# A change to a kernel

A Trainium2 kernel in raw Bass for eight cores. Each change is traced through the code before it is run; then its result is given, and at the end why.

## The inputs

From the reference program:

~~~python
D_MODEL = 2048
BATCH = 4
SEQ = 2048
DEPTH = 1
DEC_BATCH = 128
DEC_SEQ = 4
PAST_LEN = 16384
PAGE_SIZE = 128
POOL_WINDOWS = (2, 4, 8, 16)
N_POOL_GROUPS = len(POOL_WINDOWS)
D_POOL = D_MODEL // 2
POOL_GROUP = D_POOL // N_POOL_GROUPS
POOL_BUF = max(POOL_WINDOWS) - 1
N_HEADS = 4
HEAD_QK = D_MODEL // (2 * N_HEADS)
HEAD_V = D_MODEL // N_HEADS
MLSTM_CHUNK = 64
D_FF = ((8 * D_MODEL // 3 + 255) // 256) * 256
PLE_DIM = 256
EPS = 1e-6
kernel_name = 'hybrid_pool_mlstm_decoder_step'
def setup_inputs(seed: int = 0) -> dict:
    key = jax.random.key(seed)
    ks = jax.random.split(key, 32)
    def nrm(k, shape, scale=1.0):
        return jax.random.normal(k, shape, jnp.float32) * scale
    H, K, V = N_HEADS, HEAD_QK, HEAD_V
    n_in = D_POOL + 2 * H * K + 2 * H * V + 2 * H + 2 * D_MODEL
    return {
        'x_prompt': nrm(ks[0], (BATCH, SEQ, D_MODEL)),
        'x_sample': nrm(ks[1], (DEC_BATCH, DEC_SEQ, D_MODEL)),
        'p_prompt': nrm(ks[2], (DEPTH, BATCH, SEQ, PLE_DIM)),
        'p_sample': nrm(ks[3], (DEPTH, DEC_BATCH, DEC_SEQ, PLE_DIM)),
        'state_pool': nrm(ks[4], (DEPTH, DEC_BATCH, POOL_BUF, D_POOL)),
        'state_C': nrm(ks[5], (DEPTH, DEC_BATCH, H, K, V), 0.5),
        'state_n': nrm(ks[6], (DEPTH, DEC_BATCH, H, K), 0.5),
        'state_m': nrm(ks[7], (DEPTH, DEC_BATCH, H)),
        'g_pre_mix': 1.0 + nrm(ks[8], (DEPTH, D_MODEL), 0.05),
        'w_in': nrm(ks[9], (DEPTH, D_MODEL, n_in), D_MODEL ** -0.5),
        'b_i': nrm(ks[10], (DEPTH, H), 0.1),
        'b_f': jnp.linspace(3.0, 6.0, H, dtype=jnp.float32)[None, :] + nrm(ks[11], (DEPTH, H), 0.1),
        'w_pool_grp': nrm(ks[12], (DEPTH, N_POOL_GROUPS, POOL_GROUP, POOL_GROUP), POOL_GROUP ** -0.5),
        's_pool': 1.0 + nrm(ks[13], (DEPTH, D_POOL), 0.1),
        'g_head': 1.0 + nrm(ks[14], (DEPTH, H, V), 0.05),
        'w_pa': nrm(ks[15], (DEPTH, D_POOL, D_MODEL), D_POOL ** -0.5),
        'w_pb': nrm(ks[16], (DEPTH, H * V, D_MODEL), (H * V) ** -0.5),
        'w_out': nrm(ks[17], (DEPTH, D_MODEL, D_MODEL), D_MODEL ** -0.5),
        'g_post_mix': 1.0 + nrm(ks[18], (DEPTH, D_MODEL), 0.05),
        'g_pre_ffn': 1.0 + nrm(ks[19], (DEPTH, D_MODEL), 0.05),
        'w_gate': nrm(ks[20], (DEPTH, D_MODEL, D_FF), D_MODEL ** -0.5),
        'w_up': nrm(ks[21], (DEPTH, D_MODEL, D_FF), D_MODEL ** -0.5),
        'w_down': nrm(ks[22], (DEPTH, D_FF, D_MODEL), D_FF ** -0.5),
        'g_post_ffn': 1.0 + nrm(ks[23], (DEPTH, D_MODEL), 0.05),
        'w_ple': nrm(ks[24], (DEPTH, PLE_DIM, D_MODEL), PLE_DIM ** -0.5),
        'w_ple_gate': nrm(ks[25], (DEPTH, D_MODEL, D_MODEL), D_MODEL ** -0.5),
    }
~~~

## The kernel

This version passes the check below. Parts that the changes do not touch are left out, as marked.

~~~python
import concourse.bass as bass
import concourse.mybir as mybir
import contextlib
import numpy as np
from concourse.bass_utils import run_bass_kernel_spmd
F32 = mybir.dt.float32
BF16 = mybir.dt.bfloat16
ALU = mybir.AluOpType
AF = mybir.ActivationFunctionType
AX = mybir.AxisListType
DM = 2048
NPFX = 1024
# ... lines 13 to 22 left out
CH = ((0, 352), (352, 368), (720, 368))
# ... lines 24 to 34 left out
    def up(self, name, *event, by=1):
        self.n[name] = self.n.get(name, 0) + by
        self.value_of[(name, *event)] = self.n[name]
        return self.sem(name), by
    def landed(self, name, *event):
        return self.up(name, *event, by=16)
    def at(self, name, *event):
        return self.sem(name), self.value_of.get((name, *event), 1)
# ... lines 43 to 71 left out
class Pace:
    def __init__(self, gen, rate):
        self.gen, self.rate, self.acc = gen, rate, 0.0
    def tick(self):
        self.acc += self.rate
        while self.acc >= 1.0:
            self.acc -= 1.0
            next(self.gen, None)
    def rest(self):
        for _ in self.gen:
            pass
def flat(t):
    return t.rearrange("p a b -> p (a b)")
# ... lines 85 to 104 left out
NEARLY = NW + 2
GU_SEQ = [(fc, c) for fcs in (range(NW), range(NW, NEARLY)) for c in range(2) for fc in fcs] \
    + [(fc, 2) for fc in (2, 3, 0, 1, 4, 5)] + [(fc, c) for fc in range(NEARLY, 44) for c in range(3)]
# ... lines 108 to 115 stand in the diff
PROJ_LAST = [3 * i + 2 if i < 4 else 12 + (i - 4) * 4 + 3 for i in range(12)]
PROJ_EVAC = [("proj_act" if j % 2 == 0 else "proj_dve", j) for j in range(12)]
for _i in range(4, 12):
# ... lines 119 to 136 left out
class Layout:
    def __init__(L, nc, big, ps):
# ... lines 139 to 142 left out
        L.ps = ps
        L.x = din("x", [NPFX + T, DM])
        L.xT_in = din("xT", [48, 128, 368])
        L.pT_in = din("pT", [3, 128, 736])
        L.posh = din("posh", [1, HALO])
        L.spoolT = din("spoolT", [4, 128, 2 * NSEQ * 20])
        L.sC = din("sC", [NSEQ, 4, 256, 512])
        L.snT = din("snT", [4, 128, 32])
        L.smT = din("smT", [1, 64])
        L.smP = din("smP", [4, NSEQ])
        L.cst = din("cst", [128, NCONST])
        L.ghT_in = din("ghT", [128, 16])
        L.g_head = din("g_head", [1, 2048])
        L.wig_t = din("wig_t", [128, 128])
        L.wk_t = din("wk_t", [4, 128, 4096])
        L.wq_t = din("wq_t", [8, 128, 2048])
        L.wv_t = din("wv_t", [16, 128, 2048])
        L.wo_t = din("wo_t", [4, 128, 8192])
        L.wu_t = din("wu_t", [8, 128, 2048])
        L.wpool_t = din("wpool_t", [128, 2048])
        L.wmg_t = din("wmg_t", [16, 128, 7168])
        L.wout_t = din("wout_t", [16, 128, 2048])
        L.wgu_t = din("wgu_t", [44, 128, 4096])
        L.wdn_t = din("wdn_t", [16, 128, 5632])
        L.wpg_t = din("wpg_t", [16, 128, 2304])
        L.y_out = dout("y", [48, 128, 368])
        L.poolP = dout("poolP", [128, 120])
        L.CP = dout("CP", [4, 256, 512])
        L.nP = dout("nP", [128, 8])
        L.mP = dout("mP", [1, 4])
        L.poolS = dout("poolS", [4, 128, 480])
        L.CS = dout("CS", [NSEQ, 4, 256, 512])
        L.nS = dout("nS", [4, 128, 32])
        L.mS = dout("mS", [4, NSEQ])
        L.x1s = nc.dram_tensor("x1s", [3, 128, 16 * 368], F32).ap()
        L.fsc = nc.dram_tensor("fsc", [128, DN_KEPT * 368], F32).ap()
        A = L.A = Arena(big, SBUF_BYTES)
        B = Bump(A, 0, SBUF_BYTES)
        L.csb = B.alloc([128, NCONST], F32)
# ... lines 182 to 185 left out
        L.identF, L.tri, L.triS, L.onesS = take(128), take(128), take(64, 64), take(64, 64)
        L.selE, L.selT = take(17, 64), take(64, 16)
        L.gT, L.spT, L.bibc, L.bfbc = take(16), take(8), take(4), take(4)
        L.g1T, L.g2T, L.g3T = take(16), take(16), take(16)
        L.sel = L.selE[:, 0:16]
        L.identB = B.alloc([128, 128], BF16)
        L.onesF = B.alloc([128, 128], F32)
        L.onesB = B.alloc([128, 128], BF16)
        L.ghT = B.alloc([128, 16], F32)
        L.kts = B.alloc([64, 4, 256], BF16)
        L.vts2 = B.alloc([128, 4, 512], BF16)
        L.vts = L.vts2[0:64]
        L.mhalf = B.alloc([128, 1], F32)
        L.gst = B.alloc([128, 17, 16], F32)
        L.dmbS = B.alloc([64, 4], F32)
        L.bLS = B.alloc([64, 4], F32)
        L.mxrow = B.alloc([1, 64], F32)
        L.bLrow = B.alloc([1, 64], F32)
        L.mrun = B.alloc([1, 4], F32)
        L.emf = B.alloc([128, 4], F32)
        L.scr = B.alloc([128, 96], F32)
        L.ssz = B.alloc([128, 64], F32)
        L.wg = B.alloc([128, 16, 8], BF16)
        L.nZ = B.alloc([128, 4, 2], F32)
        L.emR = B.alloc([128, 64], F32)
        L.decR = B.alloc([128, 64], F32)
        L.dec_t = B.alloc([4, 64], F32)
        L.wkS = B.alloc([64, 4], F32)
        L.mnew_sm = B.alloc([16, 4], F32)
        L.mprevT = B.alloc([4, 16], F32)
        L.BD = B.alloc([4, 4, 16], F32)
        L.icnt = B.alloc([128, 4, HALO], F32)
        L.hT = B.alloc([128, 16, HALO + T], BF16)
        o_R1 = L.o_R1 = B.p
        L.bmT = B.alloc([128, 16, T], BF16)
        L.HnM = A.view(o_R1 + 1536, [128, 16, 8, 128], BF16)
        o_R3 = B.p
        L.kT = B.alloc([128, 8, T], BF16)
        L.aT = L.kT
        o_R2 = B.p
        L.wo_ = [B.alloc([128, 16, 512], BF16) for _ in range(2)]
        L.wkq = [A.view(o_R2 + i * 8192, [128, 16, 256], BF16) for i in range(4)]
        o_R4 = B.p
        L.qT = B.alloc([128, 2, 2, T], BF16)
        L.vtok = B.alloc([128, 9, 1024], BF16)
# ... lines 231 to 235 left out
        L.xbuf = [xst[XBUF[i]] for i in range(17)]
        PB = Bump(A, o_R5, o_END)
        L.hTP = PB.alloc([128, 16, NPFX], BF16)
        L.kP = PB.alloc([128, 8, 1024], BF16)
        L.xbf = [A.view(o_R3 + i * 4096, [128, DM], BF16) for i in range(2)]
        L.xjk = A.view(o_R3 + 8192, [128, DM], BF16)
        L.gbuf = A.view(o_R4 + 24576, [128, 9, 32], F32)
        L.pgst = A.view(o_R4 + 24576 + 1152, [128, 8, 4], F32)
        L.psT = [ps[:, i * 1024:(i + 1) * 1024].bitcast(BF16).rearrange("p (a b) -> p a b", a=16) for i in range(2)]
        LB = Bump(A, o_R5, o_END)
        L.Zst = LB.alloc([128, 2, 1024], F32)
        L.Zbf = LB.alloc([128, 2, 1024], BF16)
        L.nbf = LB.alloc([128, 2, 2], BF16)
        o_samp = LB.p
        L.Cb = [LB.alloc([128, 2, 2, 512], BF16) for _ in range(3)]
        L.qe = [LB.alloc([128, 2, 64], BF16) for _ in range(2)]
        L.qn = [LB.alloc([128, 2, 64], F32) for _ in range(2)]
        L.sgo_s = [LB.alloc([128, 4, 64], F32) for _ in range(2)]
        L.Sp_s = [LB.alloc([64, 64], BF16) for _ in range(2)]
        L.ebR = [LB.alloc([128, 64], F32) for _ in range(2)]
        L.ebD = LB.alloc([64, 64], F32)
        L.wkm = LB.alloc([64, 16], F32)
        L.wkmb = [LB.alloc([64, 16], BF16) for _ in range(2)]
        L.nsT = [LB.alloc([128, 2, 16], F32) for _ in range(2)]
        L.hN = LB.alloc([128, 4, 64], F32)
        L.hQ = LB.alloc([128, 4, 64], F32)
        L.dnR = LB.alloc([128, 64], F32)
        L.rsR = LB.alloc([128, 64], F32)
        o_samp_end = LB.p
        L.so = [LB.alloc([128, 512], F32) for _ in range(2)]
        L.bmb = [LB.alloc([128, 512], BF16) for _ in range(3)]
        L.Sp = [LB.alloc([128, 128], BF16) for _ in range(3)]
# ... lines 268 to 355 left out
    def bank(L, i, n=512):
        return L.ps[:, i * 512: i * 512 + n]
# ... lines 358 to 363 left out
def pe_program(pe, L, S):
# ... lines 365 to 536 left out
    def sample_units(v):
# ... lines 538 to 546 left out
        for k in range(2):
            s_ = 2 * s2 + k
# ... lines 549 to 735 left out
    nu = 0
    def free_u(nu):
        if nu < 2:
            pe.wait_ge(*at("step_act", 1, "so", 14 + nu))
        elif nu == 2:
            pe.wait_ge(*at("step_dve", 1, "bm", 15))
        elif nu == 3:
            pe.wait_ge(*at("step_act", 1, "bmT", 15))
        elif nu >= 4:
            pe.wait_ge(*at("pool_act", "bank", nu - 4))
    def mix(g, banks, nu):
        for c in (2 * g, 2 * g + 1):
            for t0, n in CH:
                if g:
                    free_u(nu)
                elif nu >= 4:
                    pe.wait_ge(*at("pool_act", "mix 0", nu - 4))
                b_ = bank(banks[nu % 4], n)
# ... lines 754 to 758 left out
                ins.then_inc(*up("pool_pe", "bank" if g else "mix 0", nu))
                nu += 1
        return nu
    side.rate = 0.6
    for k, c in enumerate(U_ORDER):
        pe.wait_ge(*at(U_IN[k % 5], "u", k))
        for t0 in (0, 368, 736):
            free_u(nu)
            for kc in range(16):
                ins = pe.matmul(bank(ub[nu % 4], 368), L.wur[k % 5][:, kc, :], L.hT[:, kc, t0:t0 + 368],
                                start=kc == 0, stop=kc == 15)
            ins.then_inc(*up("pool_pe", "bank", nu))
            if nu == 1:
                to_features(1, 15)
            nu += 1
            side.tick()
        if c % 2 == 1 and k >= 3:
            if k == 3:
                pe.wait_ge(*at("wpl"))
            nu = mix(c // 2 + 1, ub, nu)
    side.rest()
    it = 0
    for c in range(16):
        w = L.wmg[c % 2]
# ... lines 783 to 797 stand in the diff
                ins = pe.matmul(pgb, w[:, 16 + kc, :], L.hT[:, kc, HALO + t0:HALO + t0 + n], start=kc == 0, stop=kc == 15)
            ins.then_inc(*up("merge_pe", "gb", it))
            if it == 0:
                mix(0, (4, 5, 6, 7), 0)
            if it >= 2:
                pe.wait_ge(*at("merge_dve", "ya", it - 2))
            for kc in range(16):
                ins = pe.matmul(pyb, w[:, 40 + kc, :], L.bmT[:, kc, t0:t0 + n], start=kc == 0, stop=kc == 15)
            ins.then_inc(*up("merge_pe", "yb", it))
            if it == 0:
                pe.wait_ge(*at("pool_act", "mix 0", 5))
            for kc in range(8):
                ins = pe.matmul(pya, w[:, 32 + kc, :], L.aT[:, kc, t0:t0 + n], start=kc == 0, stop=kc == 7)
            ins.then_inc(*up("merge_pe", "ya", it))
# ... lines 812 to 818 left out
    def norm2(c, pb):
        column_sums(c, "acc2", L.acc2[:, 0, 0:CH[c][1]], pb)
    for c in range(3):
        t0, n = CH[c]
        for q in range(8):
            m = c * 8 + q
            bb = (0, 2, 6)[m % 3]
            if q == 1 and c > 1:
                norm2(c - 2, 5)
            if q == 0:
                pe.wait_ge(*at("merge_dve", "mg", 45 + c))
            if m == 0:
                pe.wait_ge(*at("merge_act", "b", 46))
            if m in (1, 2):
                pe.wait_ge(*at("merge_dve", "ya", 45 + m))
            if m >= 3:
                pe.wait_ge(*at("out_act", "y", m - 3))
            pe.wait_ge(*at("wout%d" % q))
            for j in range(2):
                for kc in range(16):
                    ins = pe.matmul(bank(bb + j, n), L.wot[2 * q + j][:, kc, :], L.mgT[:, kc, t0:t0 + n], start=kc == 0, stop=kc == 15)
# ... lines 840 to 842 left out
    def state_updates():
        yield
        for u in range(64):
            pe.wait_ge(*at("state_dve", "kw", u))
            if u >= 1:
                pe.wait_ge(*at("state_dve", "C", u - 1))
            for dc in range(2):
                ins = pe.matmul(bank(6 + dc), L.kwm[u % 3][:, dc * 128:(dc + 1) * 128], L.vts2[:, u // 16, :], start=True, stop=True)
# ... lines 851 to 853 left out
    for it, (fc, c) in enumerate(GU_SEQ):
        w = L.wgu[gu_slot(fc)]
        t0, n = CH[c]
        bb = (it % 3) * 2
# ... lines 858 to 866 left out
        for half in range(2):
            for kc in range(16):
                if it == GU_FIRST[c] and half == 0 and kc % 2 == 0:
                    pe.wait_ge(*at("out_act", "h2T", c, kc // 2))
                ins = pe.matmul(bank(bb + half, n), w[:, 16 * half + kc, :], L.h2T[c][:, kc, :], start=kc == 0, stop=kc == 15)
# ... lines 872 to 879 left out
        if it >= 12:
            if it == 12:
                pe.wait_ge(*at("out_dve", "rs2", 2))
            side.tick()
    side.rest()
    def norm3(c):
        n = CH[c][1]
        pe.wait_ge(*at("down_dve", "acc", DN_LAST[c]))
        if c == 0:
            pe.wait_ge(*at("state_dve", "C", 63))
        else:
            pe.wait_ge(*at("down_dve", "rs3", c - 1))
        pe.matmul(bank(6, n), L.onesF, L.acc3[c][:, 0:n], start=True, stop=True).then_inc(*up("down_pe", "acc3", c))
    for it, (b, c) in enumerate(DN_SEQ):
# ... lines 894 to 896 left out
        if c == 0:
            pe.wait_ge(*at("wdn%d" % (b % 4), b))
# ... lines 899 to 905 stand in the diff
    for it, (b, c) in enumerate(PL_SEQ):
        t0, n = CH[c]
        bb = (it % 3) * 2
        pg, pp = bank(bb, n), bank(bb + 1, n)
# ... lines 910 to 916 left out
        else:
            pe.wait_ge(*at("ple_dve", "e", it - 3))
# ... lines 919 to 927 left out
def act_program(act, L, S):
# ... lines 929 to 1092 left out
    def prompt(pair, side):
        bps = bank(3)[:, 256:512].bitcast(BF16).rearrange("p (a b) -> p a b", b=128)
        act.wait_ge(*at("proj_dve", pair, 43))
        act.copy(flat(L.Zbf), flat(L.Zst)).then_inc(*up("step_act", pair, "Zbf", -1))
        def sigmoid_o(i):
            act.wait_ge(*at("step_pe", pair, "o", i))
            if i >= 2:
                act.wait_ge(*at("step_dve", pair, "bm", i - 2))
            act.activation(L.so[i % 2], bank(i % 2), AF.Sigmoid).then_inc(*up("step_act", pair, "so", i))
        def norm_and_state(i):
# ... lines 1103 to 1105 left out
            act.wait_ge(*at("step_dve", pair, "d4", i))
            if i >= 3:
                act.wait_ge(*at("step_pe", pair, "bmT", i - 3))
# ... lines 1109 to 1111 left out
            if tt < 7:
                act.wait_ge(*at("step_dve", pair, "Z", i))
                act.copy(L.Zbf[:, hp, :], L.Zst[:, hp, :]).then_inc(*up("step_act", pair, "Zbf", i))
        def to_features(i):
            tt, hp = STEPS[i]
            h = pair * 2 + hp
            act.wait_ge(*at("step_pe", pair, "bmT", i))
            if pair == 0 and i == 0:
                act.wait_ge(*at("pair_dve", "H moved"))
            act.copy(L.bmT[:, h * 4:(h + 1) * 4, tt * 128:(tt + 1) * 128], bps).then_inc(*up("step_act", pair, "bmT", i))
        sigmoid_o(0)
        for i in range(16):
# ... lines 1124 to 1126 left out
            side.tick()
# ... lines 1128 to 1139 left out
    nu = 0
    def mix(g, banks, nu):
        for c in (2 * g, 2 * g + 1):
            for t0, n in CH:
                act.wait_ge(*at("pool_pe", "bank" if g else "mix 0", nu))
                act.mul(L.aT[:, c, t0:t0 + n], bank(banks[nu % 4], n), L.spT[:, c:c + 1]).then_inc(
                    *up("pool_act", "bank" if g else "mix 0", nu))
                nu += 1
        return nu
    side.rate = 0.6
    for k, c in enumerate(U_ORDER):
        for t0 in (0, 368, 736):
            act.wait_ge(*at("pool_pe", "bank", nu))
# ... lines 1153 to 1155 left out
            act.copy(L.uT[(c // 2) % 2][:, c % 2, t0:t0 + 368], bank(ub[nu % 4], 368)).then_inc(*up("pool_act", "bank", nu))
            nu += 1
            side.tick()
        if c % 2 == 1 and k >= 3:
            nu = mix(c // 2 + 1, ub, nu)
    side.rest()
    it = 0
    for c in range(16):
        for t0, n in ((0, 512), (512, 512), (1024, 64)):
            bb = (it % 2) * 4
            if it == 0:
                mix(0, (4, 5, 6, 7), 0)
            act.wait_ge(*at("merge_pe", "ga", it))
            if it == 0:
# ... lines 1170 to 1176 stand in the diff
    def rsqrt(dst, which, c):
        act.wait_ge(*at("out_dve", which, c))
# ... lines 1179 to 1181 left out
    def residual(c, q):
        t0, n = CH[c]
        place = X1_AT[c * 8 + q]
        xv = L.x1b[place][:, :, 0:n]
        act.wait_ge(*at("out_dve", "x1", c, q))
        if q == 0:
            if c > 0:
                act.wait_ge(*at("out_pe", "acc2", c - 1))
            act.activation(L.acc2[:, :, 0:n], xv, AF.Square).then_inc(*up("out_act", "sq2", c, q))
        else:
            if q >= 3:
                act.wait_ge(*at("out_dve", "acc2", c, q - 2))
            act.activation(L.sqb[q % 2][:, :, 0:n], xv, AF.Square).then_inc(*up("out_act", "sq2", c, q))
        act.dma_start(out=L.x1s[c][:, 2 * q * n:(2 * q + 2) * n].rearrange("p (a n) -> p a n", a=2), in_=xv).then_inc(
            *landed(X1_OUT[c * 8 + q], c, q))
        if (c, q) == (2, 0):
            act.wait_ge(*at("x1s late", 1, 7))
        for j in range(2):
            k = 2 * q + j
            ins = act.mul(L.h2T[c][:, k, :], xv[:, j, :], L.g2T[:, k:k + 1])
        ins.then_inc(*up("out_act", "h2T", c, q))
    for c in range(3):
        n = CH[c][1]
        for q in range(8):
            m = c * 8 + q
            bb = (0, 2, 6)[m % 3]
            pv = L.ps[:, bb * 512:(bb + 2) * 512].rearrange("p (a b) -> p a b", a=2)[:, :, 0:n]
            if c > 0:
                if q == 0:
                    rsqrt(L.rs1[:, 0:CH[c - 1][1]], "rs1", c - 1)
                else:
                    if q == 1 and c > 1:
                        rsqrt(L.rs2[c - 2][:, 0:CH[c - 2][1]], "rs2", c - 2)
                    residual(c - 1, q - 1)
                    if q == 7:
                        residual(c - 1, 7)
# ... lines 1218 to 1229 left out
    for it, (fc, c) in enumerate(GU_SEQ):
# ... lines 1231 to 1234 left out
        if it == 11:
            rsqrt(L.rs2[2][:, 0:CH[2][1]], "rs2", 2)
# ... lines 1237 to 1246 stand in the diff
        act.activation(dst, dst, AF.Ln).then_inc(*up("down_act", "ln", c))
        act.wait_ge(*at("down_act", "ln", c))
        act.activation(dst, dst, AF.Exp, scale=-0.5).then_inc(*up("down_act", "rs3", c))
    def features(c, b):
        act.wait_ge(*at("down_dve", "x2", c, b))
        act.copy(L.x2T[c][:, b, :], L.x2c[c][:, b, :]).then_inc(*up("down_act", "x2T", c, b))
    for it, (b, c) in enumerate(DN_SEQ):
        n = CH[c][1]
        pb = bank(it % 6, n)
        if c > 0 and b >= 12:
            if b == 12:
                rsqrt3(c - 1)
            for k in DN_POST[b - 12]:
# ... lines 1260 to 1267 left out
        else:
            if it >= 5:
                act.wait_ge(*at("down_dve", "acc", it - 2))
# ... lines 1271 to 1281 left out
    todo = iter(range(16))
    for it, (b, c) in enumerate(PL_SEQ):
# ... lines 1284 to 1297 stand in the diff
    dve.memset(L.onesF, 1.0).then_inc(*up("front_dve", "onesF"))
    dve.memset(L.mhalf, -0.5).then_inc(*up("front_dve", "mhalf"))
# ... lines 1300 to 1302 left out
    dve.memset(flat(L.gst), 0.0).then_inc(*up("front_dve", "zeros"))
    dve.memset(flat(L.vts2[64:128]), 0.0).then_inc(*up("front_dve", "vts zero"))
# ... lines 1305 to 1325 left out
    def gates(s0):
# ... lines 1327 to 1334 left out
        dve.tensor_tensor(v3(0), G[:, :, 4:8], bc(L.bfbc), ALU.add).then_inc(*up("gate_dve", s0, "zf"))
        dve.wait_ge(*at("gate_act", s0, "sp"))
        dve.tensor_scalar(g(3), g(2), -1.0, None, ALU.mult).then_inc(*up("gate_dve", s0, "lf"))
        dve.tensor_tensor(v3(4), G[:, :, 0:4], bc(L.bibc), ALU.add).then_inc(*up("gate_dve", s0, "ig"))
# ... lines 1339 to 1344 left out
        if s0:
            dve.tensor_tensor(g(6), g(5), g(7), ALU.add).then_inc(*up("gate_dve", s0, "dl"))
        else:
            dve.tensor_tensor(g(6), g(5), g(7), ALU.add).then_inc(*up("gate_dve", s0, "dl own"))
            dve.memset(sfx[:, 28:32], 0.0).then_inc(*up("gate_dve", "after", 7))
            for t_ in range(6, -1, -1):
                dve.wait_ge(*at("gate_dve", "after", t_ + 1))
                dve.tensor_tensor(sfx[:, t_ * 4:t_ * 4 + 4], sfx[:, t_ * 4 + 4:t_ * 4 + 8], g(7)[:, t_ * 4 + 4:t_ * 4 + 8],
                                  ALU.add).then_inc(*up("gate_dve", "after", t_))
            dve.wait_ge(*at("gate_dve", "after", 0))
            dve.tensor_tensor(g(6), g(6), sfx, ALU.add).then_inc(*up("gate_dve", s0, "dl"))
# ... lines 1356 to 1363 left out
    def gates_sample():
# ... lines 1365 to 1367 left out
        dve.tensor_tensor(zf, gps[0:64, 4:8], L.bfbc[0:64], ALU.add).then_inc(*up("gate_dve", 16, "zf"))
        dve.wait_ge(*at("gate_act", 16, "sp"))
        dve.tensor_scalar(lf, sp, -1.0, None, ALU.mult).then_inc(*up("gate_dve", 16, "lf"))
        dve.tensor_tensor(ig, gps[0:64, 0:4], L.bibc[0:64], ALU.add).then_inc(*up("gate_dve", 16, "ig"))
# ... lines 1372 to 1574 left out
    def prompt(pair, side):
# ... lines 1576 to 1579 left out
        dve.tensor_copy(L.nbf, L.nZ[:, pair * 2:pair * 2 + 2, :]).then_inc(*up("step_dve", pair, "nbf", -1))
# ... lines 1581 to 1590 left out
        def chunk(i):
# ... lines 1592 to 1596 left out
            dve.tensor_scalar(d3, D, L.gst[:, slot, 8 + h:9 + h], None, ALU.max).then_inc(*up("step_dve", pair, "d3", i))
            dve.wait_ge(*at("step_dve", pair, "d3", i))
            dve.scalar_tensor_tensor(d3, D, -1.0, d3, ALU.mult, ALU.max).then_inc(*up("step_dve", pair, "d3b", i))
            dve.wait_ge(*at("step_dve", pair, "d3b", i))
            dve.reciprocal(d4, d3).then_inc(*up("step_dve", pair, "d4", i))
            dve.scalar_tensor_tensor(L.nZ[:, h, :], L.nZ[:, h, :], dec, un, ALU.mult, ALU.add).then_inc(
                *up("step_dve", pair, "nZ", i))
            dve.wait_ge(*at("step_pe", pair, "kv", i))
            dve.wait_ge(*at("step_act", pair, "Zbf", i - 2 if i >= 2 else -1))
            Z = L.Zst[:, hp, :]
            dve.scalar_tensor_tensor(Z, Z, dec, L.ps[:, 5 * 512:7 * 512], ALU.mult, ALU.add).then_inc(
                *up("step_dve", pair, "Z", i))
            if tt < 7:
                dve.wait_ge(*at("step_dve", pair, "nZ", i))
                dve.tensor_copy(L.nbf[:, hp, :], L.nZ[:, h, :]).then_inc(*up("step_dve", pair, "nbf", i))
            else:
                dve.wait_ge(*at("step_dve", pair, "Z", i))
                dve.wait_ge(*at("gate_act", "emf"))
                dve.tensor_scalar(Z, Z, L.emf[:, h:h + 1], None, ALU.mult).then_inc(*up("step_dve", pair, "C out", hp))
                dve.tensor_scalar(L.nZ[:, h, :], L.nZ[:, h, :], L.emf[:, h:h + 1], None, ALU.mult).then_inc(
                    *up("step_dve", pair, "n out", hp))
        scores(0)
        scores(1)
        for i in range(16):
# ... lines 1621 to 1625 left out
            dve.scalar_tensor_tensor(L.bmb[i % 3], N, col(i, 4), L.so[i % 2], ALU.mult, ALU.mult).then_inc(
                *up("step_dve", pair, "bm", i))
            side.tick()
    dve.wait_ge(*at("posh"))
    for g in range(3, -1, -1):
        dve.tensor_scalar(L.icnt[:, g, :], L.icnt[:, 0, :], 1.0, float(WINDOW[g]), ALU.add, ALU.min).then_inc(
# ... lines 1632 to 1644 left out
    prompt(1, side)
    dve.wait_ge(*at("pool_dve", "cnt", 0))
    def window_means(k, c):
# ... lines 1648 to 1653 stand in the diff
        dve.tensor_copy(e[:, j, :, 15:19], u[:, HALO + NM:HALO + T].rearrange("p (s j) -> p s j", j=4)).then_inc(
            *up("pool_dve", "ext", c))
        cur, step, bi = u[:, 0:HALO + NM], 1, 0
        while step < w:
            nxt = L.sab[bi]
            if step > 1:
                dve.wait_ge(*at("pool_dve", "sum", c, step // 2))
# ... lines 1661 to 1666 stand in the diff
        dve.wait_ge(*at("pool_dve", "head", c))
        if k >= 4:
            dve.wait_ge(*at("pool_pe", "bank", MIX_LAST[g + 2]))
# ... lines 1670 to 1673 left out
        while step < w:
# ... lines 1675 to 1677 left out
            dve.tensor_tensor(nxt[:, :, step:19], cur[:, :, step:19], cur[:, :, 0:19 - step], ALU.add).then_inc(
                *up("pool_dve", "esum", c, step))
            cur, step, bi = nxt, step * 2, bi ^ 1
        dve.wait_ge(*at("pool_dve", "esum", c, w // 2))
        dve.scalar_tensor_tensor(z[:, NM:T].rearrange("p (s j) -> p s j", j=4), cur[:, :, 15:19], 1.0 / w, e[:, j, :, 15:19],
# ... lines 1683 to 1690 stand in the diff
    for c in range(16):
        for t0, n in ((0, 512), (512, 512), (1024, 64)):
            bb = (it % 2) * 4
            sa, sb = L.sga[(it + 1) % 2][:, 0:n], L.sgb[(it + 1) % 2][:, 0:n]
            dve.wait_ge(*at("merge_pe", "yb", it))
# ... lines 1696 to 1702 stand in the diff
            dve.wait_ge(*at("merge_dve", "ya", it))
            dve.tensor_tensor(L.mgT[:, c, t0:t0 + n], sa, sb, ALU.add).then_inc(*up("merge_dve", "mg", it))
            it += 1
    def add1(c, q):
# ... lines 1707 to 1711 left out
        dve.tensor_tensor(a1, a1, L.sqa[:, :, 0:n], ALU.add).then_inc(*up("out_dve", "acc1", c, q))
    def add2(c, q):
        n = CH[c][1]
        a2 = L.acc2[:, :, 0:n]
        dve.wait_ge(*at("out_act", "sq2", c, q))
        if q >= 2:
            dve.wait_ge(*at("out_dve", "acc2", c, q - 1))
        dve.tensor_tensor(a2, a2, L.sqb[q % 2][:, :, 0:n], ALU.add).then_inc(*up("out_dve", "acc2", c, q))
    def fold(which, acc, c):
        n = CH[c][1]
        dve.wait_ge(*at("out_dve", which, c, 7))
        dve.tensor_tensor(acc[:, 0, 0:n], acc[:, 0, 0:n], acc[:, 1, 0:n], ALU.add).then_inc(*up("out_dve", which, c))
    def mean_eps(dst, which, sums, c, pb):
        n = CH[c][1]
        dve.wait_ge(*at("out_pe", sums, c))
        dve.tensor_scalar(dst[:, 0:n], bank(pb, n), 1.0 / DM, EPS, ALU.mult, ALU.add).then_inc(*up("out_dve", which, c))
    def residual(c, q):
        n = CH[c][1]
        m = c * 8 + q
        y, xv = L.yp[m % NYP][:, :, 0:n], L.x1b[X1_AT[m]][:, :, 0:n]
        dve.wait_ge(*at("out_act", "y", m))
        if q == 0:
            dve.wait_ge(*at("out_act", "rs1", c))
        for j in range(2):
            k = 2 * q + j
            ins = dve.scalar_tensor_tensor(y[:, j, :], y[:, j, :], L.g1T[:, k:k + 1], L.rs1[:, 0:n], ALU.mult, ALU.mult)
        ins.then_inc(*up("out_dve", "y", c, q))
        dve.wait_ge(*at("out_dve", "y", c, q))
        dve.wait_ge(*(at("xp late", 1, 7) if X1_AT[m] >= 3 else at(X1_IN[m], c, q)))
        dve.tensor_tensor(xv, y, xv, ALU.add).then_inc(*up("out_dve", "x1", c, q))
    for c in range(3):
        for q in range(8):
            if c > 0:
                if q == 0:
                    if c == 2:
                        add1(1, 7)
                    fold("acc1", L.acc1, c - 1)
                    if c == 2:
                        add2(0, 7)
                        fold("acc2", L.acc2, 0)
                    mean_eps(L.rs1, "rs1", "acc1", c - 1, 4)
                else:
                    if q == 1 and c > 1:
                        mean_eps(L.rs2[c - 2], "rs2", "acc2", c - 2, 5)
                    residual(c - 1, q - 1)
# ... lines 1757 to 1760 left out
                    if q == 7:
                        residual(c - 1, 7)
                        add2(c - 1, 6)
            elif q >= 1:
                add1(0, q)
    def state_updates():
# ... lines 1767 to 1776 left out
        for u in range(64):
            cf = flat(L.Cs[u % 3])
            dve.wait_ge(*at("state_pe", u))
            dve.wait_ge(*at("Cs%d" % (u % 3), "in", u))
            dve.scalar_tensor_tensor(cf, cf, L.decR[:, u:u + 1], L.ps[:, 6 * 512:8 * 512], ALU.mult, ALU.add).then_inc(
                *up("state_dve", "C", u))
# ... lines 1783 to 1785 left out
    def keys(u):
        h, s_ = u // 16, u % 16
        if u >= 3:
            dve.wait_ge(*at("state_pe", u - 3))
        dve.tensor_scalar(L.kwm[u % 3][0:64], L.kts[:, h, :], L.wkm4[:, h, s_:s_ + 1], None, ALU.mult).then_inc(*up("state_dve", "kw", u))
    side = Pace(state_updates(), 66.0 / 118)
    for it, (fc, c) in enumerate(GU_SEQ):
        n = CH[c][1]
        bb = (it % 3) * 2
        if it == 0:
            add1(2, 7)
            fold("acc1", L.acc1, 2)
            add2(1, 7)
            fold("acc2", L.acc2, 1)
        if it == 1:
            mean_eps(L.rs1, "rs1", "acc1", 2, 6)
            mean_eps(L.rs2[1], "rs2", "acc2", 1, 7)
        if it == 11:
            mean_eps(L.rs2[2], "rs2", "acc2", 2, 7)
        s_, u_, r_ = L.sil[it % 2][:, 0:n], L.usc[:, 0:n], L.rs2[c][:, 0:n]
# ... lines 1806 to 1810 left out
        dve.tensor_tensor(s_, bank(bb, n), r_, ALU.mult).then_inc(*up("gu_dve", "gate", it))
        dve.wait_ge(*at("gu_pe", 1, it))
        dve.tensor_tensor(u_, bank(bb + 1, n), r_, ALU.mult).then_inc(*up("gu_dve", "up", it))
        dve.wait_ge(*at("gu_dve", "up", it))
        dve.wait_ge(*at("gu_act", it))
        if it == 12:
            for q in range(5, 8):
# ... lines 1818 to 1832 stand in the diff
    def mean_eps3(c):
        n = CH[c][1]
        dve.wait_ge(*at("down_pe", "acc3", c))
        if c > 0:
            dve.wait_ge(*at("down_dve", "f", c - 1, 15))
        dve.tensor_scalar(L.rs3[:, 0:n], bank(6, n), 1.0 / DM, EPS, ALU.mult, ALU.add).then_inc(*up("down_dve", "rs3", c))
    def residual3(c, b):
        n = CH[c][1]
        f_, x_ = L.fh[c][b], L.x2c[c][:, b, :]
# ... lines 1842 to 1849 left out
        if b % 4 == 0:
            dve.wait_ge(*at("x2c%d" % (b // 4), c))
        dve.scalar_tensor_tensor(f_, f_, L.g3T[:, b:b + 1], L.rs3[:, 0:n], ALU.mult, ALU.mult).then_inc(*up("down_dve", "f", c, b))
        dve.wait_ge(*at("down_dve", "f", c, b))
        dve.tensor_tensor(x_, x_, f_, ALU.add).then_inc(*up("down_dve", "x2", c, b))
    for it, (b, c) in enumerate(DN_SEQ):
        n = CH[c][1]
        if c > 0 and b >= 12:
            if b == 12:
                mean_eps3(c - 1)
            for k in DN_POST[b - 12]:
                residual3(c - 1, k)
        if b > 0:
# ... lines 1863 to 1866 left out
            else:
                dve.wait_ge(*at("down_dve", "acc", DN_SEQ.index((b - 1, c))))
            dve.tensor_tensor(a3, a3, L.sq3[it % 2][:, 0:n], ALU.add).then_inc(*up("down_dve", "acc", it))
    mean_eps3(2)
# ... lines 1871 to 1887 stand in the diff
        pool.dma_start(out=L.xbuf[i], in_=L.x[i * 128:(i + 1) * 128, :]).then_inc(*landed(X_IN[i], i))
    def key_load(q):
        pool.dma_start(out=flat(L.wkq[q]), in_=L.wk_t[q]).then_inc(*landed("wk%d" % q, 0))
    def prepare(i):
# ... lines 1892 to 1896 left out
        pool.tensor_scalar(t1, L.ssz[0:n, i:i + 1], 1.0 / DM, EPS, ALU.mult, ALU.add).then_inc(*up("front_pool", "ms", i))
# ... lines 1898 to 1903 left out
    pool.dma_start(out=flat(L.wg), in_=L.wig_t).then_inc(*landed("wig"))
# ... lines 1905 to 1913 left out
    def ring_load(pair, i):
        s = i % L.nring[pair]
        pool.dma_start(out=flat(L.ring_of[pair][s]), in_=L.q_or_v(pair, i)).then_inc(*landed("ring%d" % s, pair, i))
    def wo_load(pair, k):
# ... lines 1918 to 1923 left out
        pool.dma_start(out=flat(L.wo_[hp][:, part * 8:(part + 1) * 8, :]), in_=L.wo_t[h][:, part * 4096:(part + 1) * 4096]).then_inc(
            *landed("wo%d%d" % (hp, part), h))
    def state_load(v):
# ... lines 1927 to 1929 left out
        for k in range(2):
            pool.dma_start(out=L.Cb[v % 3][:, k], in_=L.sC[2 * s2 + k, h].rearrange("(dc p) e -> p dc e", p=128)).then_inc(
                *landed("Cb%d" % (v % 3), v))
    def samples(pair):
        for h in (pair * 2, pair * 2 + 1):
# ... lines 1935 to 1937 left out
            sg = L.sgo_s[h % 2]
            pool.tensor_tensor(sg, sg, L.ghT[:, h * 4:h * 4 + 4].unsqueeze(2).broadcast_to([128, 4, 64]), ALU.mult).then_inc(
# ... lines 1940 to 1949 left out
    def projections(pair, pre, side):
        nr = L.nring[pair]
        for i in range(pre, nr):
            if pair == 0 and i == 0:
                pool.wait_ge(*at("front_pe", "nZ"))
                pool.wait_ge(*at("front_dve", "halo"))
            if pair == 1:
                pool.wait_ge(*(at("step_pe", 0, "kv", 15), at("step_act", 0, "bmT", 15))[i - 4])
# ... lines 1958 to 2043 left out
    def out_load(b):
        pool.dma_start(out=flat(L.wot[b]), in_=L.wout_t[b]).then_inc(*landed("wout%d" % (b // 2)))
# ... lines 2046 to 2049 left out
    pool.dma_start(out=flat(L.wmg[1]), in_=L.wmg_t[1]).then_inc(*landed("wmg1", 1))
    for c in range(16):
        if c + 2 < 16:
            pool.wait_ge(*at("merge_pe", "ya", 3 * c + 2))
            pool.dma_start(out=flat(L.wmg[c % 2]), in_=L.wmg_t[c + 2]).then_inc(*landed("wmg%d" % (c % 2), c + 2))
        if c == 4:
            pool.wait_ge(*at("sample_dve", 3, "bmT"))
            for k in range(2):
                pool.wait_ge(*at("ns%d" % k, "out", 2 + k))
                pool.wait_ge(*at("CP%d" % k, 1))
        if 4 <= c < 13:
            out_load(c - 4)
        if c == 14:
            pool.wait_ge(*at("merge_pe", "ya", 44))
            for b in range(9, 12):
                out_load(b)
    pool.wait_ge(*at("merge_pe", "ya", 47))
    for b in range(12, 15):
        out_load(b)
    pool.wait_ge(*at("merge_dve", "mg", 47))
    out_load(15)
    def gu_load(fc):
        for k in range(4):
            part = slice(k * 1024, k * 1024 + 1024)
            pool.dma_start(out=flat(L.wgu[gu_slot(fc)])[:, part], in_=L.wgu_t[fc][:, part]).then_inc(
# ... lines 2075 to 2082 left out
    def down_load(b):
        for k in range(4):
            part = slice(k * 1408, k * 1408 + 1408)
            pool.dma_start(out=flat(L.wdt[b % 4])[:, part], in_=L.wdn_t[b][:, part]).then_inc(*landed("wdn%d" % (b % 4), b))
# ... lines 2087 to 2098 left out
    def ple_load(b):
        for k in range(2):
            part = slice(k * 1152, k * 1152 + 1152)
            pool.dma_start(out=flat(L.wpt[b % 6])[:, part], in_=L.wpg_t[b][:, part]).then_inc(*landed("wpt%d" % (b % 6), b))
    for it, (b, c) in enumerate(DN_SEQ):
# ... lines 2104 to 2106 left out
        if c == 2 and 12 <= b < 15:
            i, n = b - 12, CH[b - 12][1]
            pool.wait_ge(*at("down_pe", "f", it))
            ple_load(2 * i)
            ple_load(2 * i + 1)
# ... lines 2112 to 2117 stand in the diff
def sp_program(sp, L, S):
    at, landed = S.at, S.landed
    def x_load(i):
# ... lines 2121 to 2125 left out
    sp.dma_start(out=flat(L.icnt)[:, 0:HALO], in_=L.posh.partition_broadcast(128).rearrange("p a b -> p (a b)")).then_inc(
# ... lines 2127 to 2137 left out
    def samples(pair):
        for h in (pair * 2, pair * 2 + 1):
# ... lines 2140 to 2144 left out
            sp.dma_start(out=flat(L.nsT[hp]), in_=L.snT[h]).then_inc(*landed("ns%d" % hp, "in", h))
            yield
            yield
        for h in (pair * 2, pair * 2 + 1):
            for _ in range(8):
                yield
            sp.wait_ge(*at("sample_dve", h, "n new"))
# ... lines 2152 to 2157 stand in the diff
            "p a b -> p (a b)")).then_inc(*landed("gh", pair))
# ... lines 2159 to 2168 stand in the diff
    side.rate = 12.0 / 42
    for _ in range(44):
        side.tick()
# ... lines 2172 to 2179 stand in the diff
        if c % 2 == 0:
            if g == 3:
                sp.wait_ge(*at("step_pe", 1, "kv", 15))
                sp.wait_ge(*at("sample_dve", 3, "qn"))
            if g < 2:
# ... lines 2185 to 2190 stand in the diff
            sp.wait_ge(*at("pool_pool", "psst", c))
            sp.dma_start(out=L.poolS[g], in_=flat(L.psst)).then_inc(*landed("poolS", g))
    side.rest()
    sp.dma_start(out=L.poolP, in_=flat(L.ppst)).then_inc(*landed("poolP"))
    def x1_load(m):
        c, q, place, last = m // 8, m % 8, X1_AT[m], X1_LAST[m]
        if m == 0:
            sp.wait_ge(*at("merge_pe", "ya", 47))
# ... lines 2199 to 2204 left out
    def state_in(u):
        sp.dma_start(out=L.Cs[u % 3], in_=L.sC[u % 16, u // 16].rearrange("(dc p) e -> p dc e", p=128)).then_inc(
            *landed("Cs%d" % (u % 3), "in", u))
    def state_updates():
# ... lines 2209 to 2212 left out
        for u in range(64):
            sp.wait_ge(*at("state_dve", "C", u))
            sp.dma_start(out=L.CS[u % 16, u // 16].rearrange("(dc p) e -> p dc e", p=128), in_=L.Cs[u % 3]).then_inc(
# ... lines 2216 to 2221 left out
    for it in range(len(GU_SEQ)):
        if 1 <= it < 6:
            x1_load(18 + it)
        if it >= 12:
            side.tick()
    side.rest()
    def f_back(k):
        b0, b1 = FBACK[k]
        n = CH[2][1]
        for b in range(b0, b1):
            sp.wait_ge(*at("fst%d" % (b % 3), b))
        if k == 0:
            sp.wait_ge(*at("Cs2", "out", 62))
        if k == 3:
            sp.wait_ge(*at("down_dve", "x2", 1, 11))
        if k == 4:
            sp.wait_ge(*at("down_dve", "x2", 1, 14))
        sp.dma_start(out=L.fback[k], in_=L.fsc[:, b0 * n:b1 * n]).then_inc(*landed("fback%d" % k))
    def x2_loads(c):
# ... lines 2241 to 2246 stand in the diff
                sp.wait_ge(*at("down_dve", "x2", c - 1, 4 * q))
            sp.dma_start(out=flat(L.x2c[c][:, 4 * q:4 * q + 4, :]), in_=L.x1s[c][:, 4 * q * n:(4 * q + 4) * n]).then_inc(
                *landed("x2c%d" % q, c))
    f_back(0)
    x2_loads(0)
    f_back(1)
# ... lines 2253 to 2263 stand in the diff
        sp.wait_ge(*at("ns%d" % k, "out", 2 + k))
        sp.wait_ge(*at("CP%d" % k, 1))
# ... lines 2266 to 2418 left out
~~~

## The check

Each version is built for the chip and then run in the instruction-level simulator with its race detector on. The run must end, and the outputs must be finite and agree with the reference within bounds. A version can fail by a data race, a semaphore race, a deadlock, NaN or inf, wrong values, a read of memory that it has not written, or a refusal by the build. The simulator fills memory that was never written with NaN and refuses most reads of bytes that still belong to an earlier tile. The race detector takes semaphore waits and drains, with what follows from them, as order. Queue order serves between TensorE's matmuls and transposes, except in the row-tile case below; on another engine it does not order a compute instruction's write after an earlier compute instruction's read, whatever the distance. It also counts as data races, when nothing orders them, two engines on one PSUM bank and 32-partition quadrant, reads included; two matmuls from different row tiles of one tiling mode into one bank and quadrant; and two Pool instructions in which different Q7 cores both read or both write the same 16 partitions, the cores being counted from each operand's start partition. A wait on an engine's compute instruction covers its earlier compute instructions. Most reads of SBUF or PSUM bytes last written under another tensor's name are refused, padding included.

## Change 1, to the kernel above

~~~diff
--- before.py
+++ after.py
@@ -108,8 +108,9 @@
 GU_FIRST = [min(i for i, u in enumerate(GU_SEQ) if u[1] == c) for c in range(3)]
 DN_SEQ = [(b, c) for b in range(12) for c in range(3)] + [(b, c) for c in range(3) for b in range(12, 16)]
 PL_SEQ = [(b, c) for c in range(3) for b in range(6)] + [(b, c) for b in range(6, 16) for c in range(3)]
-PL_POST = (1, 1, 2, 1, 2, 1, 2, 2, 1, 2, 1)
-DN_POST = ((0, 1), (2, 3, 4, 5, 6), (7, 8, 9, 10, 11), (12, 13, 14, 15))
+PL_POST = (1, 1, 2, 2, 2, 2, 2, 2, 1, 1)
+DN_POST = ((0, 1), (2, 3, 4, 5, 6, 7), (8, 9, 10, 11, 12, 13), (14, 15))
+PL_POOL = 12
 DN_KEPT = 12
 FBACK = ((0, 2), (2, 3), (3, 5), (5, 9), (9, 12))
 DN_LAST = [DN_SEQ.index((15, c)) for c in range(3)]
@@ -783,15 +784,15 @@
         pe.wait_ge(*at("wmg%d" % (c % 2), c))
         for t0, n in ((0, 512), (512, 512), (1024, 64)):
             bb = (it % 2) * 4
-            pga, pgb, pya, pyb = (bank(bb + k, n) for k in range(4))
-            if it == 0:
-                pe.wait_ge(*at("pool_act", "bank", nu - 1))
-                pe.wait_ge(*at("sample_dve", 3, "bmT"))
+            pya, pgb, pga, pyb = (bank(bb + k, n) for k in range(4))
             if it >= 2:
                 pe.wait_ge(*at("merge_act", "a", it - 2))
             for kc in range(16):
                 ins = pe.matmul(pga, w[:, kc, :], L.hT[:, kc, HALO + t0:HALO + t0 + n], start=kc == 0, stop=kc == 15)
             ins.then_inc(*up("merge_pe", "ga", it))
+            if it == 0:
+                pe.wait_ge(*at("pool_act", "bank", nu - 1))
+                pe.wait_ge(*at("sample_dve", 3, "bmT"))
             if it >= 2:
                 pe.wait_ge(*at("merge_act", "b", it - 2))
             for kc in range(16):
@@ -899,7 +900,7 @@
         if it >= 6:
             pe.wait_ge(*at("down_act", "f", it - 6))
         for kc in range(44):
-            if b == 12 and c > 0 and kc == 20:
+            if b == 12 and c > 0 and kc == 12:
                 norm3(c - 1)
             ins = pe.matmul(bank(it % 6, n), L.wdt[b % 4][:, kc, :], L.actc[c][:, kc, :], start=kc == 0, stop=kc == 43)
         ins.then_inc(*up("down_pe", "f", it))
@@ -1170,7 +1171,7 @@
                 act.wait_ge(*at("pool_pool", "psst", 1))
             if it >= 2:
                 act.wait_ge(*at("merge_dve", "mg", it - 2))
-            act.activation(L.sga[(it + 1) % 2][:, 0:n], bank(bb, n), AF.Sigmoid).then_inc(*up("merge_act", "a", it))
+            act.activation(L.sga[(it + 1) % 2][:, 0:n], bank(bb + 2, n), AF.Sigmoid).then_inc(*up("merge_act", "a", it))
             act.wait_ge(*at("merge_pe", "gb", it))
             act.activation(L.sgb[(it + 1) % 2][:, 0:n], bank(bb + 1, n), AF.Sigmoid).then_inc(*up("merge_act", "b", it))
             it += 1
@@ -1237,10 +1238,8 @@
         s_ = L.sil[it % 2][:, 0:n]
         act.wait_ge(*at("gu_dve", "gate", it))
         act.activation(s_, s_, AF.Silu).then_inc(*up("gu_act", it))
-        if 1 <= it < 8:
+        if 1 <= it < 9:
             residual(2, it - 1)
-            if it == 7:
-                residual(2, 7)
     def rsqrt3(c):
         dst = L.rs3[:, 0:CH[c][1]]
         act.wait_ge(*at("down_dve", "rs3", c))
@@ -1284,14 +1283,14 @@
         n = CH[c][1]
         act.wait_ge(*at("ple_pe", it))
         if it >= 4:
-            act.wait_ge(*at("ple_dve", "y", it - 4))
+            act.wait_ge(*at("ple_dve" if it - 4 >= PL_POOL else "ple_pool", "y", it - 4))
         elif it < 2:
             act.wait_ge(*at("down_dve", "acc", 47))
         else:
             act.wait_ge(*at("fst%d" % (it - 2), it + 7))
         act.activation(L.sg[it % 4][:, 0:n], bank((it % 3) * 2, n), AF.Sigmoid).then_inc(*up("ple_act", it))
-        if 1 <= it < 12:
-            for _ in range(PL_POST[it - 1]):
+        if 2 <= it < 12:
+            for _ in range(PL_POST[it - 2]):
                 features(2, next(todo))
 def dve_program(dve, L, S):
     up, at, bank = S.up, S.at, L.bank
@@ -1648,6 +1647,8 @@
         g, j = c // 2, c % 2
         w = WINDOW[g]
         u, z, e = L.uT[g % 2][:, j, :], L.zT[g % 2][:, j, :], L.ext[g % 2]
+        side.tick()
+        side.tick()
         for t3 in range(3):
             dve.wait_ge(*at("pool_act", "bank", U_EVAC[3 * k + t3]))
         dve.wait_ge(*at("ext%d" % (g % 2), g))
@@ -1661,6 +1662,7 @@
             dve.tensor_tensor(nxt[:, step:], cur[:, step:], cur[:, 0:HALO + NM - step], ALU.add).then_inc(
                 *up("pool_dve", "sum", c, step))
             cur, step, bi = nxt, step * 2, bi ^ 1
+        side.tick()
         hd = L.sab[bi]
         dve.wait_ge(*at("pool_dve", "sum", c, w // 2))
         dve.tensor_tensor(hd[:, 0:HALO], cur[:, HALO:2 * HALO], L.icnt[:, g, :], ALU.mult).then_inc(*up("pool_dve", "head", c))
@@ -1683,8 +1685,6 @@
                                  ALU.mult, ALU.subtract).then_inc(*up("pool_dve", "z", c))
     side.rate = 0.6
     for k, c in enumerate(U_ORDER):
-        for _ in range(3):
-            side.tick()
         window_means(k, c)
     side.rest()
     it = 0
@@ -1696,7 +1696,7 @@
             dve.wait_ge(*at("merge_act", "b", it))
             dve.tensor_tensor(sb, sb, bank(bb + 3, n), ALU.mult).then_inc(*up("merge_dve", "yb", it))
             dve.wait_ge(*at("merge_pe", "ya", it))
-            dve.tensor_tensor(sa, sa, bank(bb + 2, n), ALU.mult).then_inc(*up("merge_dve", "ya", it))
+            dve.tensor_tensor(sa, sa, bank(bb, n), ALU.mult).then_inc(*up("merge_dve", "ya", it))
             if it == 0:
                 dve.wait_ge(*at("pool_pool", "ppst", 1))
                 dve.wait_ge(*at("pool_pool", "psst", 1))
@@ -1818,15 +1818,13 @@
                 dve.wait_ge(*at(X1_OUT[16 + q], 2, q))
             dve.wait_ge(*at("out_act", "h2T", 2, 7))
         dve.tensor_tensor(L.actc[c][:, fc, :], s_, u_, ALU.mult).then_inc(*up("gu_dve", "act", it))
-        if 1 <= it < 8:
+        if 1 <= it < 9:
             residual(2, it - 1)
             if it >= 3:
                 add2(2, it - 2)
-            if it == 7:
-                residual(2, 7)
-                add2(2, 6)
-                add2(2, 7)
-                fold("acc2", L.acc2, 2)
+        if it == 9:
+            add2(2, 7)
+            fold("acc2", L.acc2, 2)
         if it >= 12:
             side.tick()
     side.rest()
@@ -1871,17 +1869,16 @@
     todo = iter(range(16))
     for it, (b, c) in enumerate(PL_SEQ):
         n = CH[c][1]
-        if 1 <= it < 12:
-            for _ in range(PL_POST[it - 1]):
+        if 2 <= it < 12:
+            for _ in range(PL_POST[it - 2]):
                 residual3(2, next(todo))
         s_, y_ = L.sg[it % 4][:, 0:n], L.yb[it % 6][:, 0:n]
         dve.wait_ge(*at("ple_act", it))
         dve.tensor_tensor(s_, s_, bank((it % 3) * 2 + 1, n), ALU.mult).then_inc(*up("ple_dve", "e", it))
-        dve.wait_ge(*at("ple_dve", "e", it))
-        if it >= 6:
+        if it >= PL_POOL:
+            dve.wait_ge(*at("ple_dve", "e", it))
             dve.wait_ge(*at("y%d" % (it % 6), it - 6))
-        dve.wait_ge(*at("down_dve", "x2", c, b))
-        dve.tensor_tensor(y_, s_, L.x2c[c][:, b, :], ALU.add).then_inc(*up("ple_dve", "y", it))
+            dve.tensor_tensor(y_, s_, L.x2c[c][:, b, :], ALU.add).then_inc(*up("ple_dve", "y", it))
 def pool_program(pool, L, S):
     up, at, landed, bank = S.up, S.at, S.landed, L.bank
     def x_load(i):
@@ -2112,6 +2109,14 @@
             pool.dma_start(out=L.pTt[i][:, :, 0:n], in_=L.pT_in[i].rearrange("p (a b) -> p a b", a=2)[:, :, 0:n]).then_inc(
                 *landed("pT%d" % i))
     for it, (b, c) in enumerate(PL_SEQ):
+        if it < PL_POOL:
+            n = CH[c][1]
+            pool.wait_ge(*at("ple_dve", "e", it))
+            if it >= 6:
+                pool.wait_ge(*at("y%d" % (it % 6), it - 6))
+            pool.wait_ge(*at("down_dve", "x2", c, b))
+            pool.tensor_tensor(L.yb[it % 6][:, 0:n], L.sg[it % 4][:, 0:n], L.x2c[c][:, b, :], ALU.add).then_inc(
+                *up("ple_pool", "y", it))
         if c == 2 and b + 6 < 16:
             pool.wait_ge(*at("ple_pe", it))
             ple_load(b + 6)
@@ -2152,6 +2157,11 @@
             sp.dma_start(out=L.nS[h], in_=flat(L.nsT[h % 2])).then_inc(*landed("ns%d" % (h % 2), "out", h))
             yield
             yield
+    def state_out(h):
+        pair, hp = h // 2, h % 2
+        sp.wait_ge(*at("step_dve", pair, "C out", hp))
+        sp.dma_start(out=L.CP[h].rearrange("(dc p) e -> p dc e", p=128),
+                     in_=L.Zst[:, hp, :].rearrange("p (d e) -> p d e", d=2)).then_inc(*landed("CP%d" % hp, pair))
     def prompt(pair, side):
         sp.wait_ge(*at("proj_pe", pair, PROJ_LAST[10]))
         sp.dma_start(out=flat(L.gh), in_=L.g_head[:, pair * 1024:(pair + 1) * 1024].partition_broadcast(128).rearrange(
@@ -2159,10 +2169,8 @@
         for i in range(16):
             tt, hp = STEPS[i]
             h = pair * 2 + hp
-            if tt == 7:
-                sp.wait_ge(*at("step_dve", pair, "C out", hp))
-                sp.dma_start(out=L.CP[h].rearrange("(dc p) e -> p dc e", p=128),
-                             in_=L.Zst[:, hp, :].rearrange("p (d e) -> p d e", d=2)).then_inc(*landed("CP%d" % hp, pair))
+            if tt == 7 and pair == 0:
+                state_out(h)
             side.tick()
     side = Pace(samples(0), 0.75)
     prompt(0, side)
@@ -2172,8 +2180,6 @@
     side.rest()
     side = Pace(samples(1), 0.75)
     prompt(1, side)
-    sp.wait_ge(*at("step_dve", 1, "n out", 1))
-    sp.dma_start(out=L.nP, in_=flat(L.nZ)).then_inc(*landed("out"))
     side.rate = 0.6
     for k, c in enumerate(U_ORDER):
         g = c // 2
@@ -2185,6 +2191,11 @@
                 sp.wait_ge(*at("pool_dve", "z", 2 * g + 5))
                 sp.wait_ge(*at("pool_pool", "psst", 2 * g + 5))
             sp.dma_start(out=L.ext[g % 2].rearrange("p a b c -> p (a b c)"), in_=L.spoolT[g]).then_inc(*landed("ext%d" % (g % 2), g))
+        if k == 2:
+            sp.wait_ge(*at("step_dve", 1, "n out", 1))
+            sp.dma_start(out=L.nP, in_=flat(L.nZ)).then_inc(*landed("out"))
+            state_out(2)
+            state_out(3)
         for _ in range(3):
             side.tick()
         if c % 2 == 1:
@@ -2241,6 +2252,8 @@
         n = CH[c][1]
         sp.wait_ge(*at("down_pe", "f", DN_SEQ.index((15, c))))
         for q in range(4):
+            if c == 2 and q == 2:
+                f_back(4)
             for k in (2 * q, 2 * q + 1):
                 sp.wait_ge(*(at("x1s late", 1, 7) if X1_AT[c * 8 + k] >= 3 else at(X1_OUT[c * 8 + k], c, k)))
             if c > 0:
@@ -2253,11 +2266,10 @@
     x2_loads(1)
     f_back(2)
     f_back(3)
-    f_back(4)
     x2_loads(2)
     for it, (b, c) in enumerate(PL_SEQ):
         n = CH[c][1]
-        sp.wait_ge(*at("ple_dve", "y", it))
+        sp.wait_ge(*at("ple_dve" if it >= PL_POOL else "ple_pool", "y", it))
         sp.dma_start(out=L.y_out[c * 16 + b][:, 0:n], in_=L.yb[it % 6][:, 0:n]).then_inc(*landed("y%d" % (it % 6), it))
     sp.wait_ge(*at("out"))
     for k in range(2):
~~~

### Trace

1. The hunks, in order.
 - Constants: `PL_POST` (10 entries), `DN_POST` regrouped, `PL_POOL = 12`.
 - PE merge: `pga` and `pya` swap banks (now `bb+2` and `bb`); two `it == 0` waits move below the `ga` matmuls.
 - PE down: `norm3` at kc 12, bank 6.
 - ACT merge: `sga` reads bank `bb + 2`.
 - ACT gate/up: `residual(2, 7)` moves to it 8.
 - ACT PLE: the wait for `sg` picks `ple_pool` or `ple_dve`; features run at its 2..11.
 - DVE: side ticks move; `ya` reads bank `bb`; the tail of `add2` moves to its 8 and 9; the `y` add stays on DVE only from it 12.
 - Pool: takes the `y` add for its 0..11 (`yb`, `sg`, `x2c`).
 - SP: `state_out(2)`, `state_out(3)` and `nP` go out at k 2; `f_back(4)` moves inside `x2_loads(2)`; the y stores wait on either semaphore.

2. Post lists. `PL_POST` sums to 1+1+2·6+1+1 = 16 over its 2..11, indices 0..9, so `next(todo)` runs 16 times on ACT and on DVE. `DN_POST` names 0..15 once each. Both counts close.

3. `norm3` at kc 12. It is issued inside the group of bank `it % 6` and writes bank 6, so the zero regions differ. For c 1 it waits on `acc` at DN_LAST[0] = 36+3 = 39. DVE adds that in trip 39, before trip 40 asks `mean_eps3(0)` for `acc3`. No cycle.

4. The add on Pool. Operands `yb`, `sg` and `x2c` are SBUF tiles; DMAs touch `yb` and `x2c`, and PSUM is still read by DVE in `e`. Pool waits `e` it, `y` landed it-6 and `x2` (c, b). ACT rewrites `sg[it % 4]` at it 4 after `ple_pool` y 0, and at it 16 after `ple_dve` y 12, because 16-4 >= 12. At it 12 DVE writes `yb[0]` after `y0` landed for it 6. These close.

5. For it >= 12 the DVE wait on `x2` is gone. Is the read of `x2c[2][:, 0, :]` at it 12 ordered after DVE's own write? All sixteen `residual3(2, ...)` are issued by it 11. The remaining `dve.wait_ge(*at("ple_dve", "e", it))` waits on a later DVE instruction, which covers the earlier ones. Closed.

6. Does Pool deadlock? At its 0..11 Pool waits on DVE and on SP's stores; `ple_load(0..5)` comes in the down loop, and the later loads begin at it 12. SP enters the store loop after `x2_loads(2)`, whose `f_back(4)` waits for `x2` (1, 14), done on DVE at (15, 2). None of that needs Pool's y. No cycle in the printed lines.

7. `f_back(4)` after q 0 and 1. `x2_loads(2)` loses the order behind `x2` (1, 14) for its first two loads. It keeps `down_pe` f 47 and `x2` (1, 0), (1, 4), and `f_back(3)` ahead of it waits `x2` (1, 11). The placement of `x2c[2]` is in left-out lines; nothing printed contradicts it.

8. Gate/up tail. ACT square 7 waits `acc2` (2, 5), which DVE adds at it 7; DVE at it 8 does `residual(2, 7)` and `add2(2, 6)`, at it 9 `add2(2, 7)` and the fold. `mean_eps` at it 11 follows. Closed as far as printed; PE's column sum is left out.

9. Merge, it 0. `ga` now writes bank 2 with no wait on `pool_act` or `sample_dve`. Which banks `ub` holds, and who last read bank 2, is left out. The last `free_u` covers only bank events to 37 of 0..41, so safety depends on `ub[2]`. Undecided.

10. Merge, middle trip it 2, bb 0. `ga` to bank 2 waits `a` 0, whose ACT read was bank 2. `yb` to bank 3 and `ya` to bank 0 come after `ya` 0, the DVE read of bank 0, with `yb` 0 before it. At it 1, bank 6 is written after `mix 0` 5, which covers nu 2. Inside the loop the swap is consistent, and ACT and DVE read the swapped banks.

11. Who takes the banks after the loop? The last trips are it 45 (bb 4), 46 (bb 0), 47 (bb 4). At it 46, bank 0 is now `pya`, read by DVE: `dve.tensor_tensor(sa, sa, bank(bb, n), ALU.mult)` giving `ya` 46. Before the change bank 0 held `pga`, read by ACT as `a` 46.

12. Out projection, m 0: `bb = (0, 2, 6)[0]` = 0, so `start` matmuls go to banks 0 and 1. The waits are `pe.wait_ge(*at("merge_dve", "mg", 45 + c))`, thus `mg` 45, then `pe.wait_ge(*at("merge_act", "b", 46))`, then `wout0`. Does any of these cover DVE's `ya` 46? DVE order is `mg` 45, `yb` 46, `ya` 46, `mg` 46, so `mg` 45 lies before it. `b` 46 on ACT precedes it: DVE waits for `b` 46 before `yb` 46. `wout0` is loaded by Pool around c 4 and 5.

13. Could PE have acquired the order earlier? In trip 47 PE waits `a` 45, `b` 45 and `ya` 45, none of them 46; `wmg1` for c 15 was loaded long before. The wait `ya` 46 is printed only for m 1 (`if m in (1, 2)`), after m 0's matmuls are issued. The left-out lines between the merge loop and `norm2` should hold the counter and `column_sums`; no wait is visible there.

14. So PE's write of bank 0 (352 columns, all quadrants) for m 0 and DVE's read of bank 0 (368-wide chunk at c 15, t0 512, n 512) are unordered. The old `b` 46 wait covered both old ACT readers of banks 0 and 1; the swap gave bank 0 a DVE reader with no matching wait. The Trainium skill's PSUM page says two engines on one bank and quadrant at once raise a collision, and that the chip does not arbitrate. The fifty-odd matmuls of trip 47 between them are only time, which the race detector does not take as order.

15. SP's `state_out` at k 2: it waits `C out`, and Pool still waits `CP` later. Whoever reuses `Zst` is in left-out lines. No printed fault.

16. Ranking: the bank 0 clash at m 0 is missing an order on every schedule; the bank 2 question at it 0 would be the same kind. The forecast is a data race on PSUM bank 0 between PE's first output-projection matmul and DVE's `ya` 46.

Verdict before the run: it fails with a data race (chance of passing: 6 in 100).

### Result

The version failed with a data race.

~~~text
PsumBankConflict: PSUM bank conflict (core 0): PE WRITE(ps) and the earlier DVE READ(ps) both use PSUM bank 0, partitions 0-31, and nothing orders them: the earlier instruction is DVE instruction #873 and engine PE is only synchronized with DVE instructions through #871.
Prior Instruction I-23619 : DVE TensorTensor out=[dt.float32@big_set+38072:[[53200, 128], [1, 512]]] in=[dt.float32@big_set+38072:[[53200, 128], [1, 512]], dt.float32@ps_set:[[4096, 128], [1, 512]]] op=AluOpType.mult  update:S[merge_dve]++1
Current Instruction I-11237 :  PE Matmult out=[dt.float32@ps_set:[[4096, 128], [1, 352]]] in=[dt.bfloat16@big_set+50544:[[106400, 128], [1, 352]], dt.bfloat16@big_set+79216:[[106400, 128], [1, 128]]] start_tensor_calc=True stop_tensor_calc=False tile_size=(128, 128) tile_position=(0, 0) 
~~~

## Trying a fix

Steps 12 and 14 found it: in the message DVE #873 is `ya` 46, and #871, PE's limit, is `mg` 45. PE's `m == 0` wait must name `ya` 46, which also covers ACT's `b` 46 read of bank 1 through DVE's wait before `yb` 46.

~~~diff
--- before.py
+++ after.py
@@ -830,5 +830,5 @@
                 pe.wait_ge(*at("merge_dve", "mg", 45 + c))
             if m == 0:
-                pe.wait_ge(*at("merge_act", "b", 46))
+                pe.wait_ge(*at("merge_dve", "ya", 46))
             if m in (1, 2):
                 pe.wait_ge(*at("merge_dve", "ya", 45 + m))
~~~

`ya` 46 follows both bank 0 and bank 1 readers, and PE has already issued what it needs, so no cycle arises. Banks 2, 3 and 6, 7 keep `ya` 46 and 47. The run passed trip 0 without a report on bank 2. Faults that the stop hid could remain in the moved gate/up tail, the late `f_back(4)` or the adds on Pool, where lines are left out. Chance of passing: 76 in 100.

The patched version passed the check.

The patched version passed, so `ya` 46 supplies the missing order. The patch cures the fault: it replaces the wait on `b` 46, which DVE's own wait carries along, and keeps the whole bank swap. All it gives up is that m 0 could start before DVE's multiply of it 46, which was the race itself. The other hunks passed only together, and the patched version was not run on a chip.

## Why change 1 failed

The rule is in the Trainium skill's PSUM page: two engines on one bank and quadrant must be ordered by a semaphore, reads included, since the hardware does not arbitrate. Before the change both bank 0 and bank 1 had ACT as their reader at it 46, and the one wait on `b` 46 protected them. On hardware a lagging DVE read could collide with PE's write or find the product already overwritten; this was not run.

The trace in hindsight. The deciding steps are 11 to 13: they found the new DVE reader of bank 0 and showed that none of the waits printed before m 0's matmuls covers it.

Step 14 is false in "368-wide chunk": that read is 512 wide, as n 512 and the message's `[1, 512]` show.

Step 9 is too narrow in "safety depends on `ub[2]`": events 38 to 41, which the last `free_u` does not cover, use all four entries of `ub`, so bank 2 in any of them raised the same question.

Steps 7, 8, 9, 13 and 15 rested partly on left-out lines. The doubt of step 9 about bank 2 is settled for the simulator: the patched version keeps the moved waits and passes.

To carry over. When a change permutes PSUM banks inside a loop, list which engine now reads each bank in the last trips, and check that the first later writer of that bank is ordered after that read: by a wait on the reader's increment, on that of a later compute instruction of the same engine, or on one that itself follows the read, as `ya` 46 follows ACT's `b` 46. Check the first trips in the same way against the readers before the loop.
